# A change to a kernel

A Trainium2 kernel in Tile for eight cores. Each change is traced through the code before it is run; then its result is given, and at the end why.

## The reference

~~~python
import jax, jax.numpy as jnp
from jax import lax
import numpy as np
D_MODEL = 1024
BATCH = 1
SEQ = 512
DEPTH = 1
GLA_HEADS = 4
GLA_QK = D_MODEL // 2
GLA_V = D_MODEL
GLA_DK = GLA_QK // GLA_HEADS
GLA_DV = GLA_V // GLA_HEADS
GLA_LOWRANK = 16
GLA_LOGIT_NORM = 16.0
HGRN_EXPAND = 128
HGRN_HEADS = D_MODEL // HGRN_EXPAND
HGRN_K = D_MODEL
HGRN_V = D_MODEL
HGRN_DV = HGRN_V // HGRN_HEADS
D_FF = ((8 * D_MODEL // 3 + 255) // 256) * 256
CONV_W = 3
CHUNK = 64
EPS = 1e-6
IN_SIZES = (GLA_QK, GLA_QK, GLA_V, GLA_V, GLA_LOWRANK,
            HGRN_K, HGRN_K, HGRN_V, HGRN_V, D_MODEL, D_MODEL)
D_IN = sum(IN_SIZES)
kernel_name = "hybrid_gla_hgrn2_convffn_adaln"
def rmsnorm(x, w):
    x32 = x.astype(jnp.float32)
    return x32 * lax.rsqrt(jnp.mean(x32 * x32, axis=-1, keepdims=True) + EPS) * w.astype(jnp.float32)
def chunk_gated_linear_attn(q, k, v, log_g, scale):
    B, T, H, dk = q.shape
    dv = v.shape[-1]
    N = T // CHUNK
    def blk(t):
        return t.astype(jnp.float32).reshape(B, N, CHUNK, H, t.shape[-1]).transpose(0, 3, 1, 2, 4)
    q, k, v, log_g = blk(q) * scale, blk(k), blk(v), blk(log_g)
    b = jnp.cumsum(log_g, axis=3)
    b_ref = b[..., CHUNK // 2 - 1:CHUNK // 2, :]
    b_last = b[..., -1:, :]
    causal = jnp.tril(jnp.ones((CHUNK, CHUNK), dtype=bool))
    scores = jnp.einsum('bhnik,bhnjk->bhnij', q * jnp.exp(b - b_ref), k * jnp.exp(b_ref - b))
    scores = jnp.where(causal, scores, 0.0)
    o_intra = jnp.einsum('bhnij,bhnjv->bhniv', scores, v)
    chunk_state = jnp.einsum('bhnjk,bhnjv->bhnkv', k * jnp.exp(b_last - b), v)
    chunk_decay = jnp.exp(b_last[..., 0, :])
    def step(S, inp):
        d, u = inp
        return d[..., None] * S + u, S
    _, S_prev = lax.scan(step, jnp.zeros((B, H, dk, dv), jnp.float32),
                         (jnp.moveaxis(chunk_decay, 2, 0), jnp.moveaxis(chunk_state, 2, 0)))
    S_prev = jnp.moveaxis(S_prev, 0, 2)
    o_inter = jnp.einsum('bhnik,bhnkv->bhniv', q * jnp.exp(b), S_prev)
    return (o_intra + o_inter).transpose(0, 2, 3, 1, 4).reshape(B, T, H, dv)
def token_mixer(h, w_in, w_gk2, b_gk2, gla_norm_w, lb, hgrn_norm_w, w_out):
    B, T, _ = h.shape
    proj = h @ w_in
    idx = np.cumsum(np.array(IN_SIZES))[:-1].tolist()
    gq, gk, gv, gg, glr, hq, hf, hi, hg, ma, mb = jnp.split(proj, idx, axis=-1)
    def heads(t, n):
        return t.reshape(B, T, n, t.shape[-1] // n)
    log_alpha = jax.nn.log_sigmoid((glr @ w_gk2 + b_gk2).astype(jnp.float32)) / GLA_LOGIT_NORM
    o_a = chunk_gated_linear_attn(heads(gq, GLA_HEADS), heads(gk, GLA_HEADS), heads(gv, GLA_HEADS),
                                  heads(log_alpha, GLA_HEADS), GLA_DK ** -0.5)
    y_a = (rmsnorm(o_a, gla_norm_w) * jax.nn.silu(heads(gg, GLA_HEADS))).reshape(B, T, GLA_V)
    sf = jax.nn.sigmoid(hf.astype(jnp.float32))
    f = lb + (1.0 - lb) * sf
    key = (1.0 - lb) * jax.nn.sigmoid(-hf.astype(jnp.float32))
    o_b = chunk_gated_linear_attn(heads(jax.nn.silu(hq), HGRN_HEADS), heads(key, HGRN_HEADS),
                                  heads(hi, HGRN_HEADS), heads(jnp.log(f), HGRN_HEADS), HGRN_EXPAND ** -0.5)
    y_b = (rmsnorm(o_b, hgrn_norm_w) * jax.nn.silu(heads(hg, HGRN_HEADS))).reshape(B, T, HGRN_V)
    merged = jax.nn.sigmoid(ma) * y_a + jax.nn.sigmoid(mb) * y_b
    return merged @ w_out
def conv_ffn(h, w_up, conv_w, conv_b, w_down):
    u = h @ w_up
    u = lax.conv_general_dilated(u, conv_w[:, None, :].astype(u.dtype), window_strides=(1,),
                                 padding=[(CONV_W - 1, 0)],
                                 dimension_numbers=('NWC', 'WIO', 'NWC'),
                                 feature_group_count=2 * D_FF) + conv_b
    gate, up = jnp.split(u, 2, axis=-1)
    return (jax.nn.silu(gate) * up) @ w_down
def setup_float32(seed: int = 0) -> dict:
    key = jax.random.key(0)
    ks = jax.random.split(key, 20)
    def nrm(k, shape, scale):
        return jax.random.normal(k, shape, jnp.float32) * scale
    return {
        "x": nrm(ks[0], (BATCH, SEQ, D_MODEL), 1.0),
        "c": nrm(ks[1], (BATCH, D_MODEL), 1.0),
        "w_ada": nrm(ks[2], (DEPTH, D_MODEL, 6 * D_MODEL), 0.5 * D_MODEL ** -0.5),
        "b_ada": nrm(ks[3], (DEPTH, 6 * D_MODEL), 0.02),
        "norm_mix_w": 1.0 + nrm(ks[4], (DEPTH, D_MODEL), 0.02),
        "w_in": nrm(ks[5], (DEPTH, D_MODEL, D_IN), D_MODEL ** -0.5),
        "w_gk2": nrm(ks[6], (DEPTH, GLA_LOWRANK, GLA_QK), GLA_LOWRANK ** -0.5),
        "b_gk2": nrm(ks[7], (DEPTH, GLA_QK), 0.1),
        "gla_norm_w": 1.0 + nrm(ks[8], (DEPTH, GLA_DV), 0.02),
        "hgrn_lb": nrm(ks[9], (DEPTH + 1, HGRN_K), 0.1),
        "hgrn_norm_w": 1.0 + nrm(ks[10], (DEPTH, HGRN_DV), 0.02),
        "w_out": nrm(ks[11], (DEPTH, D_MODEL, D_MODEL), D_MODEL ** -0.5),
        "norm_ffn_w": 1.0 + nrm(ks[12], (DEPTH, D_MODEL), 0.02),
        "w_up": nrm(ks[13], (DEPTH, D_MODEL, 2 * D_FF), D_MODEL ** -0.5),
        "conv_w": nrm(ks[14], (DEPTH, CONV_W, 2 * D_FF), CONV_W ** -0.5),
        "conv_b": nrm(ks[15], (DEPTH, 2 * D_FF), 0.02),
        "w_down": nrm(ks[16], (DEPTH, D_FF, D_MODEL), D_FF ** -0.5),
        "final_norm_w": 1.0 + nrm(ks[17], (D_MODEL,), 0.02),
    }
def reference_float32(x, c, w_ada, b_ada, norm_mix_w, w_in, w_gk2, b_gk2, gla_norm_w, hgrn_lb,
              hgrn_norm_w, w_out, norm_ffn_w, w_up, conv_w, conv_b, w_down, final_norm_w):
    out_dtype = x.dtype
    lb_all = jnp.cumsum(jax.nn.softmax(hgrn_lb.astype(jnp.float32), axis=0), axis=0)
    c_act = jax.nn.silu(c.astype(jnp.float32))
    h_res = x
    for l in range(DEPTH):
        ada = c_act @ w_ada[l] + b_ada[l]
        sh_a, sc_a, g_a, sh_f, sc_f, g_f = [t[:, None, :] for t in jnp.split(ada, 6, axis=-1)]
        h = rmsnorm(h_res, norm_mix_w[l]) * (1.0 + sc_a) + sh_a
        h_res = h_res + g_a * token_mixer(h, w_in[l], w_gk2[l], b_gk2[l], gla_norm_w[l],
                                          lb_all[l], hgrn_norm_w[l], w_out[l])
        h = rmsnorm(h_res, norm_ffn_w[l]) * (1.0 + sc_f) + sh_f
        h_res = h_res + g_f * conv_ffn(h, w_up[l], conv_w[l], conv_b[l], w_down[l])
    return rmsnorm(h_res, final_norm_w).astype(out_dtype)
_drawn_inputs = setup_float32
def setup_float32(seed=0):
    import zlib
    import numpy as np
    out = dict(_drawn_inputs(seed))
    spreads = {}
    factors = {'b_ada': 2.736,
     'norm_mix_w': 8.0,
     'w_gk2': 2.728,
     'b_gk2': 8.0,
     'gla_norm_w': 27.145,
     'hgrn_lb': 8.0,
     'hgrn_norm_w': 22.985,
     'norm_ffn_w': 22.748,
     'conv_b': 21.99,
     'final_norm_w': 8.503}
    for name, (base, spread) in spreads.items():
        noise = np.random.default_rng([zlib.crc32(name.encode()), seed]).standard_normal(out[name].shape)
        drawn = base * np.exp(spread * noise) if base else spread * noise
        out[name] = __import__('jax').numpy.asarray(drawn.astype(out[name].dtype))
    for name, factor in factors.items():
        out[name] = (out[name] * factor).astype(out[name].dtype)
    return out
def setup_inputs():
    return {k: jnp.asarray(v).astype(jnp.bfloat16) for k, v in setup_float32(0).items()}
def reference(**inputs):
    out = reference_float32(**{k: v.astype(jnp.float32) for k, v in inputs.items()})
    return jax.tree.map(lambda v: v.astype(jnp.bfloat16), out)
~~~

## The kernel

This version passes the check below. Parts that the changes do not touch are left out, as marked.

~~~python
import numpy as np
import ml_dtypes
from concourse import mybir
import concourse.bass as bass
from concourse.alu_op_type import AluOpType as OP
BF = mybir.dt.bfloat16
F32 = mybir.dt.float32
ACT = mybir.ActivationFunctionType
AX = mybir.AxisListType
R8 = ("core_a", "core_b", "hbm")
R4 = ("core_a", "core_b")
EPS = 1e-6
OFF = dict(gq=0, gk=512, gv=1024, gg=2048, glr=3072, hq=3088, hf=4112, hi=5136, hg=6160, ma=7184, mb=8208)
def input_shard_spec():
    return {
# ... lines 16 to 18 left out
        "b_gk2": (None, R4),
        "gla_norm_w": (None, "hbm"),
        "hgrn_lb": (None, R8),
    }
def kernel(tc, ins, outs):
    nc = tc.nc
    v, s, g, te = nc.vector, nc.scalar, nc.gpsimd, nc.tensor
# ... lines 26 to 36 left out
    with tc.sbuf_pool(name="sb", bufs=1) as sb, tc.sbuf_pool(name="wk", bufs=1) as wk, \
            tc.psum_pool(name="ps", bufs=1) as ps, tc.manual_schedule(engines={mybir.EngineType.Activation, mybir.EngineType.SP}):
        def pj(name, shape=(128, 512), dt=F32):
            return ps.tile(list(shape), dt, name=name, tag="pj", bufs=3)
        def la(name, shape=(128, 512), dt=F32):
            return ps.tile(list(shape), dt, name=name, tag="la", bufs=2)
        def tl(name, shape, dt=F32, **kw):
            return sb.tile(list(shape), dt, name=name, **kw)
        def wt(name, shape, dt=F32, **kw):
            return wk.tile(list(shape), dt, name=name, **kw)
# ... lines 47 to 53 left out
        rowsA = tl("rowsA", (56, 128), BF)
        rowsB = tl("rowsB", (19, 128), BF)
        gt0 = tl("gt0", (1, 8))
        gt1 = tl("gt1", (1, 8))
        vec = tl("vec", (128, 80))
        cvr = tl("cvr", (8, 352), BF)
        cvv = tl("cvv", (128, 3, 8))
        ident = tl("ident", (128, 128), BF)
        mask = tl("mask", (128, 4, 64), mybir.dt.int16)
        rst = tl("rst", (128, 512))
        sel = tl("sel", (128, 8))
        wrow = tl("wrow", (128, 256), BF)
        one1024 = tl("one1024", (128, 128), BF)
        epsc = tl("epsc", (128, 1))
        wglr = tl("wglr", (128, 8, 32), BF)
        wgk0 = tl("wgk0", (16, 128), BF)
        wgs = tl("wgs", (128, 128), BF)
        whh = tl("whh", (128, 8, 2, 128), BF)
        wqk = tl("wqk", (128, 8, 2, 128), BF)
        wv = tl("wv", (128, 8, 2, 128), BF)
        wg = tl("wg", (128, 8, 4, 128), BF)
        wout = tl("wout", (128, 8, 1024), BF)
        wup = tl("wup", (128, 8, 2, 352), BF)
        adap = tl("adap", (128, 48))
        adag0 = tl("adag0", (128, 8, 16))
        adag1 = tl("adag1", (128, 8, 32))
        ada = tl("ada", (128, 48))
        ss = [tl(f"ss{h}", (128, 2, 2)) for h in range(NH)]
        ssg = [tl(f"ssg{h}", (128, 8, 2)) for h in range(NH)]
        merged = [tl(f"merged{h}", (128, 8, 32), BF) for h in range(NH)]
        mg = [tl(f"mg{h}", (128, 8, 32), BF) for h in range(NH)]
        h2 = [tl(f"h2{h}", (128, 8, 32), BF) for h in range(NH)]
        H2 = [tl(f"H2{h}", (128, 8, 8, 32), BF) for h in range(NH)]
        hres = tl("hres", (128, 8, 2, 32))
        act = [[tl(f"act{h}{j}", (128, TN), BF) for j in range(3)] for h in range(NH)]
        pd = [[tl(f"pd{h}{q}", (128, 8, 4, 32), BF) for q in range(2)] for h in range(NH)]
        rv = [[tl(f"rv{h}{q}", (128, 8, 4, 32), BF) for q in range(2)] for h in range(NH)]
        fin = [tl(f"fin{h}", (128, 256), BF) for h in range(NH)]
        allf = [tl(f"allf{h}", (128, 8, 256), BF) for h in range(NH)]
        fmod = tl("fmod", (128, 8))
        shared = [adag0, adag1] + ssg + mg + H2 + rv[0] + rv[1] + allf
        with tc.collective(replica_groups=[list(range(8))], shared_outs=[t[:] for t in shared], sems=len(shared)) as cc:
            semi = iter(cc.sems)
            def xchg(dst, src, **kw):
# ... lines 98 to 109 stand in the diff
                    v.tensor_scalar(t[:], t[:], c2, c3, op0=OP.add, op1=OP.mult)
                    v.tensor_tensor(y, y, t[:], op=OP.mult)
            D = nc.sync.dma_start
            GD = nc.gpsimd.dma_start
            gate_i = [0]
            def gate(dep):
                i = gate_i[0]
                gate_i[0] += 1
                D(out=gt1[0:1, i:i + 1], in_=dep)
            D(out=c_sb[:], in_=ins["c"].rearrange("o p -> p o"))
            D(out=wada[:, 0:2048], in_=ins["w_ada"][0, :, 0:2048])
            D(out=rowsA[0:48, :], in_=ins["b_ada"][0].rearrange("(k p) -> k p", p=128))
            D(out=rowsA[48:56, :], in_=ins["norm_mix_w"][0].rearrange("(k p) -> k p", p=128))
            xr = ins["x"][0].rearrange("(a p) d -> p a d", p=128)
            for a in range(4):
                D(out=x_sb[:, a, :], in_=xr[:, a, :])
            W = ins["w_in"][0].rearrange("(k p) c -> p k c", p=128)
            GD(out=ident[:], in_=ident_d[:])
# ... lines 128 to 137 stand in the diff
            v.memset(epsc[:], EPS)
            v.memset(wgs[:], 0.0)
            def warm(dep, n):
                pw = ps.tile([128, 512], F32, name="pw", tag="u", bufs=1)
                for _ in range(n):
                    te.matmul(pw[:], zz[:, 0:128], dep, start=True, stop=True)
            s.activation(c_act[:], c_sb[:], ACT.Silu)
            s.preload_act_table_set("natural_log_exp_and_others")
            rs = tl("rs", (128, 2, 4))
            lnx = tl("lnx", (128, 4))
            rstd = tl("rstd", (128, 4))
            pa = la("pa", (128, 16))
            for i in range(16):
                te.matmul(pa[:, i:i + 1], wada[:, i * 128:i * 128 + 128], c_act[:], start=True, stop=True)
            v.tensor_copy(adap[:, 0:16], pa[:])
            sm0 = next(semi)
            n0 = cc.remote_dma_broadcast_einops(adag0[:], adap[:, 0:16], remote_sem=sm0, repeat="R p f -> S p R f")
# ... lines 155 to 162 stand in the diff
                v.scalar_tensor_tensor(junk[:, 512:1024], x_sb[:, a, 512:1024], 1.0, x_sb[:, a, 512:1024], op0=OP.mult, op1=OP.mult,
                                       accum_out=rs[:, 1, a:a + 1])
                warm(x_sb[:, a, 0:512], 2)
            v.tensor_tensor(rs[:, 0, :], rs[:, 0, :], rs[:, 1, :], op=OP.add)
# ... lines 167 to 172 stand in the diff
            pv = la("pv", (128, 80), BF)
            te.transpose(pv[:, 0:56], rowsA[:], ident[0:56, 0:56])
            v.tensor_copy(vec[:, 0:56], pv[:, 0:56])
            v.tensor_reduce(ada[:, 0:16], adag0[:].rearrange("p r f -> p f r"), axis=AX.X, op=OP.add)
            v.tensor_tensor(ada[:, 0:16], ada[:, 0:16], vec[:, 0:16], op=OP.add)
            amod = tl("amod", (128, 8))
            v.scalar_tensor_tensor(amod[:], ada[:, 8:16], 1.0, vec[:, 48:56], op0=OP.add, op1=OP.mult)
            for k in range(8):
                pt = ps.tile([128, 512], F32, name="pt", tag=("pj", "o")[k % 2], bufs=(3, 2)[k % 2])
                for a in range(4):
                    te.matmul(pt[:, a * 128:a * 128 + 128], x_sb[:, a, k * 128:k * 128 + 128], dg[:, a, :], start=True, stop=True)
                if k % 2 == 0:
# ... lines 185 to 204 stand in the diff
            def wl(dst, n, off):
# ... lines 206 to 211 stand in the diff
            wl(wqk[:, :, 1, :], "gk", head)
            for i, n in enumerate(("gg", "hg", "ma", "mb")):
                wl(wg[:, :, i, :], n, own)
            D(out=mask[:].rearrange("p a c -> p (a c)"), in_=mask_d[:])
            D(out=sel[:], in_=sel_d[bass.ds(pid, 1), :].broadcast_to([128, 8]))
            D(out=wrow[:, 0:128], in_=ins["gla_norm_w"][:, :].broadcast_to([128, 128]))
            D(out=wrow[:, 128:256], in_=ins["hgrn_norm_w"][:, :].broadcast_to([128, 128]))
            for a in range(2):
                D(out=wada[:, 2048 + a * 2048:4096 + a * 2048], in_=ins["w_ada"][0, :, 2048 + a * 2048:4096 + a * 2048])
            wdn = tl("wdn", (128, 4, 1024), BF, tag="xw")
            D(out=cvr[0:6, :], in_=ins["conv_w"][0].rearrange("s (g c) -> (s g) c", g=2)[:, bass.ds(cof, 352)])
            D(out=cvr[6:8, :], in_=ins["conv_b"][0].rearrange("(g c) -> g c", g=2)[:, bass.ds(cof, 352)])
            for h in range(NH):
                D(out=xo[h * 32:h * 32 + 32, :], in_=ins["x"][0, bass.ds(pid * 32 + h * 256, 32), :])
            wor = ins["w_out"][0].rearrange("(k p) d -> p k d", p=128)
            for k in range(0, 8, 2):
                D(out=wout[:, k:k + 2, :], in_=wor[:, k:k + 2, :])
            wur = ins["w_up"][0].rearrange("(k p) (g c) -> p k g c", p=128, g=2)
            for k in range(0, 8, 2):
                for gi in range(2):
# ... lines 232 to 238 stand in the diff
            phf = pj("phf")
            proj(phf[:], whh[:, :, 1, :])
            pg = la("pg")
            for k in range(8):
                jj = k % 4
                te.matmul(pg[32 * jj:32 * jj + 32, :], wglr[:, k, :], hT[:, k, :], start=k < 4, stop=k >= 4, tile_position=(0, 32 * jj))
            glr = wt("glr", (128, 512), BF)
            v.tensor_copy(glr[:], pg[:])
            phq = pj("phq")
            proj(phq[:], whh[:, :, 0, :])
            pk = la("pk")
            te.matmul(pk[:], wgs[:], glr[:], start=True, stop=True)
            th = wt("th", (128, 512))
            qs = wt("qs", (128, 512), BF)
            s.activation(th[:], phf[:], ACT.Tanh, scale=0.5)
# ... lines 254 to 259 stand in the diff
            LG = wt("LG", (128, 2, 512))
            b = wt("b", (128, 2, 512))
            s.activation(LG[:, 1, :], th[:], ACT.Ln, bias=lbt[:, 3:4], scale=lbt[:, 2:3])
# ... lines 263 to 270 stand in the diff
                for a in range(2):
                    t0 = (a2 * 2 + a) * 128
                    for k in range(8):
                        te.matmul(pvv[:, a, :], hT[:, k, t0:t0 + 128], wv[:, k].rearrange("p g c -> p (g c)"), start=k == 0, stop=k == 7)
                s.activation(vv[:, a2 * 2:a2 * 2 + 2, :], pvv[:], ACT.Copy)
            pgq = ps.tile([128, 512], F32, name="pgq", tag="o", bufs=2)
# ... lines 277 to 284 stand in the diff
            kkf = wt("kkf", (128, 2, 512), BF)
# ... lines 286 to 297 stand in the diff
                bd = wt("bd", (128, 16, 32), bufs=2)
                v.tensor_tensor(bd[:], b4, b4[:, :, 15:16].broadcast_to([128, 16, 32]), op=OP.subtract)
                sm = wt("sm", (128, 48), bufs=2)
                g.tensor_copy(sm[:, 0:16], b4[:, :, 15])
                g.tensor_tensor(sm[:, 16:32].rearrange("p (n u) -> p n u", u=2),
# ... lines 303 to 324 stand in the diff
            def attn(h):
                oT = ps.tile([128, 2, 2, 128], F32, name="oT", tag="o", bufs=2)
                pkt = la("pkt", (128, 2, 2, 128), BF)
                for hd in (1, 0):
                    for a in range(2):
                        te.transpose(pkt[:, hd, a, :], kd[:, hd, h * 256 + a * 128:h * 256 + a * 128 + 128], ident[:])
                v.tensor_copy(kdT[:, :, 2 * h:2 * h + 2, :], pkt[:])
                psc = la("psc", (128, 2, 2, 64))
                for hd in (1, 0):
                    for c in range(4):
                        q0, gc = 64 * (c % 2), h * 4 + c
                        te.matmul(psc[q0:q0 + 64, hd, c // 2, 0:32], KK[:, hd, gc, 0:64], qq[:, hd, gc * 64:gc * 64 + 32], start=True, stop=True)
                        te.matmul(psc[q0:q0 + 64, hd, c // 2, 32:64], KK[:, hd, gc, 64:128], qq[:, hd, gc * 64 + 32:gc * 64 + 64], start=True, stop=True)
                sch = scm[:, h * 4:h * 4 + 4, :]
                for q0 in (0, 64):
                    v.copy_predicated(sch[q0:q0 + 64, :, q0:q0 + 64], mask[q0:q0 + 64], psc[q0:q0 + 64].rearrange("p a b c -> p (a b) c"))
                U = [ps.tile([128, 4, 128], F32, name="U", tag="u", bufs=1), la("U1", (128, 4, 128))]
                for hd in (1, 0):
                    for c in range(4):
                        q0, ga = 64 * (c % 2), h * 2 + c // 2
                        te.matmul(U[c % 2][:, hd * 2 + c // 2, :], kdT[q0:q0 + 64, hd, ga, :], vv[q0:q0 + 64, ga, hd * 128:hd * 128 + 128], start=True, stop=True)
                for c in range(4):
                    for hd in (1, 0):
                        q0, gc, a = 64 * (c % 2), h * 4 + c, c // 2
                        prev = S.get((hd, gc))
                        dst = oT[q0:q0 + 64, a, hd, :]
                        te.matmul(dst, sch[:, hd * 2 + a, q0:q0 + 64], vv[:, h * 2 + a, hd * 128:hd * 128 + 128], start=True, stop=prev is None)
                        if prev is not None:
                            te.matmul(dst, qe[:, hd, gc * 64:gc * 64 + 64], prev[:], start=False, stop=True)
                        if gc < 7:
                            nx = tl(f"S{hd}{gc + 1}", (128, 128), BF)
                            u_ = U[c % 2][:, hd * 2 + a, :]
                            if prev is None:
                                v.tensor_copy(nx[:], u_)
                            else:
                                v.scalar_tensor_tensor(nx[:], prev[:], ex[:, hd, 40 + gc:41 + gc], u_, op0=OP.mult, op1=OP.add)
                            S[(hd, gc + 1)] = nx
                return oT
            def gates(h):
                for a in (2 * h, 2 * h + 1):
                    pgt = pj("pgt")
                    for k in range(8):
                        te.matmul(pgt[:], hT[:, k, a * 128:a * 128 + 128], wg[:, k].rearrange("p g c -> p (g c)"), start=k == 0, stop=k == 7)
                    sg = wt("sg", (128, 256), BF, bufs=2)
                    tm = wt("tm", (128, 256), BF, bufs=2)
                    s.activation(sg[:], pgt[:, 0:256], ACT.Silu)
# ... lines 371 to 382 stand in the diff
                v.tensor_tensor(s8[:], ssg[h][:], sel[:].unsqueeze(2).broadcast_to([128, 8, 2]), op=OP.mult)
# ... lines 384 to 390 stand in the diff
                    m2 = wt("m2", (128, 128), BF, bufs=2)
                    v.scalar_tensor_tensor(m2[:], oT[:, a, 1, :], rr[:, 1, a:a + 1], G[:, h * 2 + a, 128:256], op0=OP.mult, op1=OP.mult)
                    v.scalar_tensor_tensor(m1[:], oT[:, a, 0, :], rr[:, 0, a:a + 1], G[:, h * 2 + a, 0:128], op0=OP.mult, op1=OP.mult)
                    v.tensor_tensor(m1[:], m1[:], m2[:], op=OP.add)
                    te.transpose(pm[:, a, :], m1[:], ident[:])
                v.tensor_copy(merged[h][:].rearrange("p r t -> p (r t)"), pm[:].rearrange("p a t -> p (a t)"))
# ... lines 397 to 408 stand in the diff
                px = la("px", (128, 8, 64), BF)
                for k in range(8):
                    te.transpose(px[:, k, :], xo[:, k * 128:k * 128 + 128], ident[0:64, 0:64])
                v.tensor_copy(xoT[:], px[:])
                pc = la("pc", (128, 3, 8), BF)
                for j, m in JM:
                    te.transpose(pc[0:m, j, :], cvr[:, j * 128:j * 128 + m], ident[0:8, 0:8])
                    v.tensor_copy(cvv[0:m, j, :], pc[0:m, j, :])
            def post(h):
                py = la("py", (128, 8, 32))
                for j in range(8):
                    for r in range(8):
                        te.matmul(py[:, j, :], wout[:, r, j * 128:j * 128 + 128], mg[h][:, r, :], start=r == 0, stop=r == 7)
                hr = hres[:, :, h, :]
                tmp = wt("tmp", (128, 8, 32), tag="y", bufs=2)
                v.tensor_tensor(tmp[:], py[:], bc8(ada[:, 16:24], 32), op=OP.mult)
                v.tensor_tensor(hr, tmp[:], xoT[:, :, h * 32:h * 32 + 32], op=OP.add)
                sq2 = wt("sq2", (128, 8, 32), BF, tag="sq3", bufs=2)
                s.activation(sq2[:], hr, ACT.Square)
                pq = la("pq", (128, 32))
                for j in range(8):
                    te.matmul(pq[:], one1024[:], sq2[:, j, :], start=j == 0, stop=j == 7)
                hA = wt("hA", (128, 8, 32), bufs=2)
                v.tensor_tensor(hA[:], hr, bc8(fmod[:], 32), op=OP.mult)
                l2 = wt("l2", (128, 32), bufs=2)
                r2 = wt("r2", (128, 32), bufs=2)
                v.tensor_scalar(l2[:], pq[:], EPS, None, op0=OP.add)
                rsqrt(r2[:], l2[:], (128, 32), "p")
                v.tensor_tensor(hA[:], hA[:], r2[:].unsqueeze(1).broadcast_to([128, 8, 32]), op=OP.mult)
                v.tensor_tensor(h2[h][:], hA[:], bc8(ada[:, 24:32], 32), op=OP.add)
                xchg(H2[h][:].rearrange("p r k t -> p r (k t)"), h2[h][:].rearrange("p k t -> p (k t)"), repeat="R p f -> S p R f")
            ub = {}
            def ffn(h, j):
                m = JM[j][1]
                pu = pj("pu", (128, 2, TN))
                for gi in range(2):
                    for k in range(8):
                        te.matmul(pu[0:m, gi, :], wup[:, k, gi, j * 128:j * 128 + m], H2[h][:, :, k, :], start=k == 0, stop=k == 7)
                u = tl(f"ub{h}{j}", (128, 2, TN + 2), BF)
                ub[(h, j)] = u
                if h == 0:
                    g.memset(u[0:m, :, 0:2], 0.0)
                else:
                    g.tensor_copy(u[0:m, :, 0:2], ub[(h - 1, j)][0:m, :, TN:TN + 2])
                s.activation(u[0:m, :, 2:TN + 2], pu[0:m], ACT.Copy)
                cas = []
                for gi in range(2):
                    w = [cvv[0:m, j, si * 2 + gi:si * 2 + gi + 1] for si in range(4)]
                    ca = wt("ca", (128, TN), BF, bufs=4)
                    s.activation(ca[0:m], pu[0:m, gi, :], ACT.Identity, bias=w[3], scale=w[2])
                    cas.append(ca)
                for gi in range(2):
                    w = [cvv[0:m, j, si * 2 + gi:si * 2 + gi + 1] for si in range(4)]
                    ca = cas[gi]
                    v.scalar_tensor_tensor(ca[0:m], u[0:m, gi, 1:TN + 1], w[1], ca[0:m], op0=OP.mult, op1=OP.add)
                    v.scalar_tensor_tensor(ca[0:m], u[0:m, gi, 0:TN], w[0], ca[0:m], op0=OP.mult, op1=OP.add)
                return cas
            def ffn_act(h, j, cas):
                m = JM[j][1]
                sl = wt("sl", (128, TN), BF, bufs=2)
                s.activation(sl[0:m], cas[0][0:m], ACT.Silu)
                v.tensor_tensor(act[h][j][0:m, :], sl[0:m], cas[1][0:m], op=OP.mult)
            pps = {}
            def down_mm(h, js):
                if (h, 0) not in pps:
                    for q, (tg, nb) in enumerate((("o", 2), ("o", 2), ("u", 1), ("pj", 3))):
                        pps[(h, q)] = ps.tile([128, 2, TN], F32, name="pp", tag=tg, bufs=nb)
                for j in js:
                    m = JM[j][1]
                    for q in range(4):
                        for i in range(2):
                            jd = q * 2 + i
                            te.matmul(pps[(h, q)][:, i, :], wdn[0:m, j, jd * 128:jd * 128 + 128], act[h][j][0:m, :],
                                      start=j == 0 and i == 0, stop=j == 2 and i == 1)
            def down_x(h):
                for q in range(4):
                    dst = pd[h][q // 2][:, :, (q % 2) * 2:(q % 2) * 2 + 2, :]
                    src = pps[(h, q)][:].rearrange("p i (r t) -> p r i t", r=8)
                    if q % 2:
                        v.tensor_copy(dst, src)
                    else:
                        s.activation(dst, src, ACT.Copy)
                    if q % 2:
                        xchg(rv[h][q // 2][:].rearrange("p r i t -> p r (i t)"), pd[h][q // 2][:].rearrange("p r i t -> p r (i t)"),
                             rearrange="R p S f -> S p R f")
            def final(h):
                py = la("pdn", (128, 8, 32))
                for q in range(2):
                    for r in range(8):
                        te.matmul(py[:, 4 * q:4 * q + 4, :], ident[:], rv[h][q][:, r, :, :], start=r == 0, stop=r == 7)
                y = wt("y", (128, 8, 32), bufs=2)
                sq3 = wt("sq3", (128, 8, 32), BF, bufs=2)
                hv = hres[:, :, h, :]
                for q in range(2):
                    sl_ = slice(4 * q, 4 * q + 4)
                    v.tensor_tensor(y[:, sl_], py[:, sl_], ada[:, 40 + 4 * q:44 + 4 * q].unsqueeze(2).broadcast_to([128, 4, 32]), op=OP.mult)
                    v.tensor_tensor(y[:, sl_], y[:, sl_], hv[:, sl_], op=OP.add)
                    s.activation(sq3[:, sl_], y[:, sl_], ACT.Square)
                pq = la("pq3", (128, 32))
                for j in range(8):
                    te.matmul(pq[:], one1024[:], sq3[:, j, :], start=j == 0, stop=j == 7)
                v.tensor_tensor(y[:], y[:], bc8(vec[:, 64:72], 32), op=OP.mult)
                l3 = wt("l2", (128, 32), bufs=2)
                r3 = wt("r2", (128, 32), bufs=2)
                v.tensor_scalar(l3[:], pq[:], EPS, None, op0=OP.add)
                rsqrt(r3[:], l3[:], (128, 32), "p")
                yb = wt("yb", (128, 8, 32), BF, bufs=2)
                v.tensor_tensor(yb[:], y[:], r3[:].unsqueeze(1).broadcast_to([128, 8, 32]), op=OP.mult)
                pf = la("pf", (128, 2, 128))
                for i in range(2):
                    for q in range(4):
                        te.matmul(pf[32 * q:32 * q + 32, i, :], yb[:, q * 2 + i, :], ident[:], start=True, stop=True, tile_position=(0, 32 * q))
                v.tensor_copy(fin[h][:], pf[:].rearrange("p i d -> p (i d)"))
# ... lines 522 to 531 stand in the diff
            post(0)
            post(1)
            c00 = ffn(0, 0)
            c01 = ffn(0, 1)
            ffn_act(0, 0, c00)
            c02 = ffn(0, 2)
            ffn_act(0, 1, c01)
            ffn_act(0, 2, c02)
            c10 = ffn(1, 0)
            down_mm(0, (0, 1, 2))
            ffn_act(1, 0, c10)
            down_x(0)
# ... lines 544 to 552 stand in the diff
~~~

## The check

Each version is built for the chip and then run in the instruction-level simulator with its race detector on. The run must end, and the outputs must be finite and agree with the reference within bounds. A version can fail by a data race, a semaphore race, a deadlock, NaN or inf, wrong values, a read of memory that it has not written, or a refusal by the build. The simulator fills memory that was never written with NaN and refuses most reads of bytes that still belong to an earlier tile. Tile gives a tile its slot at its first write; tiles of one tag take their slots in the order in which the code first writes them, while other ready work may be reordered; a deadlock over slots is found when the kernel is built.

## Change 1, to the kernel above

~~~diff
--- before.py
+++ after.py
@@ -98,12 +98,12 @@
                 sm = next(semi)
                 n = cc.remote_dma_broadcast_einops(dst, src, remote_sem=sm, **kw)
                 cc.wait_inc(sm, n, acquire=[dst])
-            def rsqrt(dst, x, shape, tag):
+            def rsqrt(dst, x, shape, tag, gain=1.0):
                 y = dst
                 t = wt("nt" + tag, shape, bufs=2)
                 I32 = mybir.dt.int32
                 v.tensor_scalar(y.bitcast(I32), x.bitcast(I32), -0.5, float(0x5F3759DF), op0=OP.mult, op1=OP.add)
-                for c1, c2, c3 in ((-10.0 / 3, 5.0, 0.375),):
+                for c1, c2, c3 in ((-10.0 / 3, 5.0, 0.375 * gain),):
                     v.tensor_tensor(t[:], y, y, op=OP.mult)
                     v.scalar_tensor_tensor(t[:], t[:], 1.0, x, op0=OP.mult, op1=OP.mult)
                     v.scalar_tensor_tensor(t[:], t[:], c1, t[:], op0=OP.add, op1=OP.mult)
@@ -128,10 +128,8 @@
             g.memset(wglr[:], 0.0)
             GD(out=wglr[:, :, 0:16], in_=W[:, :, OFF["glr"]:OFF["glr"] + 16])
             GD(out=wgk0[:], in_=ins["w_gk2"][0])
-            GD(out=rowsB[0:1, :], in_=ins["b_gk2"][:, :])
-            GD(out=rowsB[1:3, :], in_=ins["hgrn_lb"][:, :])
-            GD(out=rowsB[3:11, :], in_=ins["norm_ffn_w"][0].rearrange("(k p) -> k p", p=128))
-            GD(out=rowsB[11:19, :], in_=ins["final_norm_w"].rearrange("(k p) -> k p", p=128))
+            region = tc.manual_schedule(engines={mybir.EngineType.DVE, mybir.EngineType.Pool})
+            region.__enter__()
             zz = tl("zz", (128, 512), BF)
             v.memset(zz[:], 0.0)
             v.memset(one1024[:], 1.0 / 1024)
@@ -155,8 +153,6 @@
             g.tensor_copy(gt0[0:1, 0:1], adap[0:1, 0:1])
             gate(gt0[0:1, 0:1])
             cc.wait_inc(sm0, n0, acquire=[adag0[:]])
-            g.memset(rst[:], 1.0)
-            g.memset(rst[:].rearrange("p (n u) -> p n u", u=64)[:, :, 0], 0.0)
             for a in range(4):
                 junk = wt("junk", (128, 1024), BF, tag="bd", bufs=2)
                 s.activation(junk[:, 0:512], x_sb[:, a, 0:512], ACT.Square, accum_out=rs[:, 0, a:a + 1])
@@ -167,6 +163,12 @@
             s.activation(lnx[:], rs[:, 0, :], ACT.Ln, bias=epsc[:], scale=1.0 / 1024)
             s.activation(rstd[:], lnx[:], ACT.Exp, scale=-0.5)
             s.preload_act_table_set("silu_and_others")
+            g.memset(rst[:], 1.0)
+            g.memset(rst[:].rearrange("p (n u) -> p n u", u=64)[:, :, 0], 0.0)
+            KK = wt("KK", (128, 2, 8, 128), BF)
+            scm = wt("scm", (128, 8, 128), BF)
+            g.memset(KK[:, :, :, 32:64], 0.0)
+            g.memset(scm[:], 0.0)
             dg = tl("dg", (128, 4, 128), BF)
             for a in range(4):
                 v.tensor_scalar(dg[:, a, :], ident[:], rstd[:, a:a + 1], None, op0=OP.mult)
@@ -185,20 +187,6 @@
                     v.tensor_scalar(hT[:, k, :], pt[:], amod[:, k:k + 1], ada[:, k:k + 1], op0=OP.mult, op1=OP.add)
                 else:
                     s.activation(hT[:, k, :], pt[:], ACT.Identity, bias=ada[:, k:k + 1], scale=amod[:, k:k + 1])
-            pvb = la("pvb", (128, 20), BF)
-            te.transpose(pvb[:, 0:19], rowsB[:], ident[0:19, 0:19])
-            v.tensor_copy(vec[:, 72:75], pvb[:, 0:3])
-            v.tensor_copy(vec[:, 56:72], pvb[:, 3:19])
-            lbt = tl("lbt", (128, 6))
-            v.tensor_tensor(lbt[:, 0:1], vec[:, 73:74], vec[:, 74:75], op=OP.subtract)
-            s.activation(lbt[:, 1:2], lbt[:, 0:1], ACT.Tanh, scale=0.5)
-            v.tensor_scalar(lbt[:, 2:3], lbt[:, 1:2], -0.25, 0.25, op0=OP.mult, op1=OP.add)
-            v.tensor_scalar(lbt[:, 3:4], lbt[:, 1:2], 0.25, 0.75, op0=OP.mult, op1=OP.add)
-            v.tensor_scalar(lbt[:, 4:5], lbt[:, 1:2], 0.25, -0.25, op0=OP.mult, op1=OP.add)
-            bgk = tl("bgk", (128, 1))
-            v.tensor_scalar(bgk[:], vec[:, 72:73], 1.0 / 16, None, op0=OP.mult)
-            for j in range(4):
-                v.tensor_scalar(wgs[32 * j:32 * j + 16, :], wgk0[:], 1.0 / 16, None, op0=OP.mult)
             head = (pid // 2) * 128
             own = pid * 128
             cof = pid * 352
@@ -206,6 +194,10 @@
                 D(out=dst, in_=W[:, :, bass.ds(OFF[n] + off, 128)])
             wl(whh[:, :, 1, :], "hf", own)
             wl(whh[:, :, 0, :], "hq", own)
+            D(out=rowsB[0:1, :], in_=ins["b_gk2"][:, :])
+            D(out=rowsB[1:3, :], in_=ins["hgrn_lb"][:, :])
+            D(out=rowsB[3:11, :], in_=ins["norm_ffn_w"][0].rearrange("(k p) -> k p", p=128))
+            D(out=rowsB[11:19, :], in_=ins["final_norm_w"].rearrange("(k p) -> k p", p=128))
             wl(wv[:, :, 0, :], "gv", own)
             wl(wv[:, :, 1, :], "hi", own)
             wl(wqk[:, :, 0, :], "gq", head)
@@ -232,7 +224,20 @@
                     D(out=wup[:, k:k + 2, gi, :], in_=wur[:, k:k + 2, gi, bass.ds(cof, 352)])
             D(out=wdn[:, 0:2, :], in_=ins["w_down"][0, bass.ds(cof, 256), :].rearrange("(j p) d -> p j d", p=128))
             D(out=wdn[0:96, 2, :], in_=ins["w_down"][0, bass.ds(cof + 256, 96), :])
-            v.tensor_scalar(wrow[:], wrow[:], 0.5, None, op0=OP.mult)
+            pvb = la("pvb", (128, 20), BF)
+            te.transpose(pvb[:, 0:19], rowsB[:], ident[0:19, 0:19])
+            v.tensor_copy(vec[:, 72:75], pvb[:, 0:3])
+            v.tensor_copy(vec[:, 56:72], pvb[:, 3:19])
+            lbt = tl("lbt", (128, 6))
+            v.tensor_tensor(lbt[:, 0:1], vec[:, 73:74], vec[:, 74:75], op=OP.subtract)
+            s.activation(lbt[:, 1:2], lbt[:, 0:1], ACT.Tanh, scale=0.5)
+            v.tensor_scalar(lbt[:, 2:3], lbt[:, 1:2], -0.25, 0.25, op0=OP.mult, op1=OP.add)
+            v.tensor_scalar(lbt[:, 3:4], lbt[:, 1:2], 0.25, 0.75, op0=OP.mult, op1=OP.add)
+            v.tensor_scalar(lbt[:, 4:5], lbt[:, 1:2], 0.25, -0.25, op0=OP.mult, op1=OP.add)
+            bgk = tl("bgk", (128, 1))
+            v.tensor_scalar(bgk[:], vec[:, 72:73], 1.0 / 16, None, op0=OP.mult)
+            for j in range(4):
+                v.tensor_scalar(wgs[32 * j:32 * j + 16, :], wgk0[:], 1.0 / 16, None, op0=OP.mult)
             def proj(dst, w):
                 for k in range(8):
                     te.matmul(dst, w[:, k, :], hT[:, k, :], start=k == 0, stop=k == 7)
@@ -254,6 +259,8 @@
             ab = wt("ab", (128, 512))
             mn = wt("mn", (128, 512))
             s.activation(ab[:], pk[:], ACT.Abs, bias=bgk[:])
+            key = wt("key", (128, 512), BF)
+            v.tensor_scalar(key[:], th[:], lbt[:, 4:5], lbt[:, 2:3], op0=OP.mult, op1=OP.add)
             v.tensor_scalar(mn[:], pk[:], bgk[:], 0.0, op0=OP.add, op1=OP.min)
             s.activation(qs[:], phq[:], ACT.Silu)
             s.preload_act_table_set("natural_log_exp_and_others")
@@ -263,8 +270,6 @@
             v.tensor_tensor_scan(b[:, 1, :], rst[:], LG[:, 1, :], 0.0, op0=OP.mult, op1=OP.add)
             s.activation(ab[:], ab[:], ACT.Exp, scale=-16.0)
             s.activation(ab[:], ab[:], ACT.Ln, bias=1.0)
-            v.scalar_tensor_tensor(LG[:, 0, :], ab[:], -1.0 / 16, mn[:], op0=OP.mult, op1=OP.add)
-            v.tensor_tensor_scan(b[:, 0, :], rst[:], LG[:, 0, :], 0.0, op0=OP.mult, op1=OP.add)
             vv = wt("vv", (128, 4, 256), BF)
             for a2 in range(2):
                 pvv = pj("pvv", (128, 2, 256))
@@ -277,8 +282,6 @@
             proj(pgq[:], wqk[:, :, 0, :])
             pgk = ps.tile([128, 512], F32, name="pgk", tag="o", bufs=2)
             proj(pgk[:], wqk[:, :, 1, :])
-            key = wt("key", (128, 512), BF)
-            v.tensor_scalar(key[:], th[:], lbt[:, 4:5], lbt[:, 2:3], op0=OP.mult, op1=OP.add)
             e1 = wt("e1", (128, 2, 512), BF)
             e2 = wt("e2", (128, 2, 512), BF)
             qq = wt("qq", (128, 2, 512), BF)
@@ -286,12 +289,8 @@
             qe = wt("qe", (128, 2, 512), BF)
             kd = wt("kd", (128, 2, 512), BF)
             ex = wt("ex", (128, 2, 48))
-            KK = wt("KK", (128, 2, 8, 128), BF)
-            scm = wt("scm", (128, 8, 128), BF)
-            g.memset(KK[:, :, :, 32:64], 0.0)
-            g.memset(scm[:], 0.0)
             sc_ = 128.0 ** -0.5
-            for hd in (1, 0):
+            def decay(hd):
                 bh = b[:, hd, :]
                 b4 = bh.rearrange("p (n u) -> p n u", u=32)
                 bc = bh.rearrange("p (n u) -> p n u", u=64)
@@ -303,22 +302,30 @@
                                 bc[:, :, 63:64].broadcast_to([128, 8, 2]), bc[:, :, 15:48:32], op=OP.subtract)
                 g.tensor_tensor(sm[:, 32:40], bc[:, :, 47], bc[:, :, 15], op=OP.subtract)
                 g.tensor_copy(sm[:, 40:48], bc[:, :, 63])
+                bdf = bd[:].rearrange("p n u -> p (n u)")
+                s.activation(e2[:, hd, :], bdf, ACT.Exp, scale=-1.0)
+                s.activation(e1[:, hd, :], bdf, ACT.Exp)
+                s.activation(ex[:, hd, :], sm[:], ACT.Exp)
+            def scaled(hd):
                 e1h, e2h = e1[:, hd, :], e2[:, hd, :]
-                bdf = bd[:].rearrange("p n u -> p (n u)")
-                s.activation(e1h, bdf, ACT.Exp)
-                s.activation(e2h, bdf, ACT.Exp, scale=-1.0)
-                s.activation(ex[:, hd, :], sm[:], ACT.Exp)
-                v.scalar_tensor_tensor(qq[:, hd, :], (qs if hd else pgq)[:], sc_, e1h, op0=OP.mult, op1=OP.mult)
                 v.tensor_tensor(kkf[:, hd, :], (key if hd else pgk)[:], e2h, op=OP.mult)
                 kk4 = kkf[:, hd, :].rearrange("p (n u) -> p n u", u=64)
                 g.tensor_copy(KK[:, hd, :, 0:32], kk4[:, :, 0:32])
                 g.tensor_copy(KK[:, hd, :, 96:128], kk4[:, :, 32:64])
+                v.scalar_tensor_tensor(qq[:, hd, :], (qs if hd else pgq)[:], sc_, e1h, op0=OP.mult, op1=OP.mult)
                 v.tensor_tensor(KK[:, hd, :, 64:96], kk4[:, :, 0:32], ex[:, hd, 32:40].unsqueeze(2).broadcast_to([128, 8, 32]), op=OP.mult)
                 v.tensor_tensor(kd[:, hd, :].rearrange("p (n u) -> p n u", u=32), kkf[:, hd, :].rearrange("p (n u) -> p n u", u=32),
                                 ex[:, hd, 16:32].unsqueeze(2).broadcast_to([128, 16, 32]), op=OP.mult)
                 v.tensor_tensor(qe[:, hd, :].rearrange("p (n u) -> p n u", u=32), qq[:, hd, :].rearrange("p (n u) -> p n u", u=32),
                                 ex[:, hd, 0:16].unsqueeze(2).broadcast_to([128, 16, 32]), op=OP.mult)
+            decay(1)
+            v.scalar_tensor_tensor(LG[:, 0, :], ab[:], -1.0 / 16, mn[:], op0=OP.mult, op1=OP.add)
+            v.tensor_tensor_scan(b[:, 0, :], rst[:], LG[:, 0, :], 0.0, op0=OP.mult, op1=OP.add)
+            decay(0)
             s.preload_act_table_set("silu_and_others")
+            scaled(1)
+            scaled(0)
+            region.__exit__(None, None, None)
             S = {}
             kdT = wt("kdT", (128, 2, 4, 128), BF)
             G = wt("G", (128, 4, 256), BF)
@@ -371,12 +378,13 @@
                     s.activation(tm[:], pgt[:, 256:512], ACT.Tanh, scale=0.5)
                     g.tensor_tensor(sg[:], sg[:], wrow[:], op=OP.mult)
                     v.scalar_tensor_tensor(G[:, a, :], tm[:], 1.0, sg[:], op0=OP.add, op1=OP.mult)
-            def merge(h, oT):
+            def stats(h, oT):
                 for hd in (0, 1):
                     for a in range(2):
                         jq = wt("jq", (128, 128), BF, bufs=2)
                         s.activation(jq[:], oT[:, a, hd, :], ACT.Square, accum_out=ss[h][:, hd, a:a + 1])
                 xchg(ssg[h][:], ss[h][:, 0, :], repeat="R p f -> S p R f")
+            def merge(h, oT):
                 sx = wt("sx", (128, 2, 2), bufs=2)
                 s8 = wt("s8", (128, 8, 2), bufs=2)
                 rr = wt("rr", (128, 2, 2), bufs=2)
@@ -384,7 +392,7 @@
                 v.tensor_reduce(sx[:, 0, :], s8[:].rearrange("p r f -> p f r"), axis=AX.X, op=OP.add)
                 v.tensor_scalar(sx[:, 0, :], sx[:, 0, :], EPS, None, op0=OP.add)
                 v.tensor_scalar(sx[:, 1, :], ss[h][:, 1, :], 1.0 / 128, EPS, op0=OP.mult, op1=OP.add)
-                rsqrt(rr[:].rearrange("p h a -> p (h a)"), sx[:].rearrange("p h a -> p (h a)"), (128, 4), "m")
+                rsqrt(rr[:].rearrange("p h a -> p (h a)"), sx[:].rearrange("p h a -> p (h a)"), (128, 4), "m", gain=0.5)
                 pm = la("pm", (128, 2, 128), BF)
                 for a in range(2):
                     m1 = wt("m1", (128, 128), BF, bufs=2)
@@ -397,12 +405,13 @@
                 xchg(mg[h][:], merged[h][:], rearrange="R p S t -> S p R t")
             def bc8(ap, n):
                 return ap.unsqueeze(2).broadcast_to([128, 8, n])
-            def ada2():
+            def ada2_send():
                 pb = la("pb", (128, 32))
                 for i in range(32):
                     te.matmul(pb[:, i:i + 1], wada[:, 2048 + i * 128:2048 + i * 128 + 128], c_act[:], start=True, stop=True)
                 v.tensor_copy(adap[:, 16:48], pb[:])
                 xchg(adag1[:], adap[:, 16:48], repeat="R p f -> S p R f")
+            def ada2():
                 v.tensor_reduce(ada[:, 16:48], adag1[:].rearrange("p r f -> p f r"), axis=AX.X, op=OP.add)
                 v.tensor_tensor(ada[:, 16:48], ada[:, 16:48], vec[:, 16:48], op=OP.add)
                 v.scalar_tensor_tensor(fmod[:], ada[:, 32:40], 1.0, vec[:, 56:64], op0=OP.add, op1=OP.mult)
@@ -522,10 +531,13 @@
                 xchg(allf[h][:], fin[h][:], repeat="R p f -> S p R f")
                 for q in range(4):
                     D(out=out[0, h * 256:h * 256 + 256, q * 256:q * 256 + 256].rearrange("(r t) d -> t r d", r=8), in_=allf[h][32 * q:32 * q + 32, :, :])
+            ada2_send()
             o0 = attn(0)
+            gates(0)
+            stats(0, o0)
             o1 = attn(1)
-            gates(0)
             gates(1)
+            stats(1, o1)
             ada2()
             merge(0, o0)
             merge(1, o1)
@@ -544,9 +556,8 @@
             c11 = ffn(1, 1)
             c12 = ffn(1, 2)
             ffn_act(1, 1, c11)
+            ffn_act(1, 2, c12)
+            down_mm(1, (0, 1, 2))
+            down_x(1)
             final(0)
-            down_mm(1, (0, 1))
-            ffn_act(1, 2, c12)
-            down_mm(1, (2,))
-            down_x(1)
             final(1)
~~~

### Trace

1. Hunks in order.
   - `rsqrt` gains `gain`, multiplying `c3`.
   - The `rowsB` loads leave the Pool queue. A second `manual_schedule` region for DVE and Pool opens before `zz`.
   - The `rst` memsets move down; `KK` and `scm` get tiles and memsets there.
   - The `pvb`/`lbt`/`bgk`/`wgs` block (tag `la`) moves below the loads.
   - `rowsB` loads go to SP after `hq`.
   - `wrow *= 0.5` is removed.
   - `key` moves before `mn`.
   - The `LG[:,0]` and `b[:,0]` lines move behind `decay(1)`.
   - The `hd` loop splits into `decay` and `scaled`; the region then exits.
   - `merge` splits into `stats` and `merge` with `gain=0.5`. `ada2` splits into `ada2_send` and `ada2`.
   - The driver order changes: `ada2_send` comes first, `gates(0)` and `stats(0)` precede `attn(1)`, and the tail runs `down_x(1)` before `final(0)`.

2. Does the gain equal the removed halving? In `rsqrt`, with r = y·y·x, the last lines give y·(r²−(10/3)r+5)·0.375·gain. At r=1 that is y·2.6667·0.375 = y, so `gain=0.5` gives y/2. `gates` builds `G = (tm+1)*sg*wrow`, which needs 0.5 because sigmoid is (1+tanh)/2. `m1` and `m2` multiply `oT` by `rr[:,0,a]` or `rr[:,1,a]`, and all four columns of `rr` came through the gained call. Both halves of `wrow` lost the factor and both halves of `rr` gained it. The calls tagged "p" keep 1.0. The values agree.

3. Who fills `rowsB` before its transpose? Four loads write rows 0, 1–2, 3–10 and 11–18, which is all 19 rows. `te.transpose(pvb[:, 0:19], rowsB[:], ...)` stands after them in the code, so Tile records the dependency. SP is in order: `gate`, `whh` twice, `rowsB`, `wv`, and so on. Can SP stall ahead of `rowsB` on something that needs `rowsB`? The gate needs `gt0`, copied from `adap`, which needs `pa`, `wada` and `c_act`. None of those needs `rowsB`. The `wdn` load, tag `xw`, may wait for an older tile of that tag (its line is left out), but it is queued after `rowsB`. No cycle is found here.

4. What does the DVE region order do? The order is the memsets, `adap`, the four `junk` accumulations, the `rs` sum, `dg`, `vec`, `ada`, `amod`, even-k `hT`, the `pvb` copies, `lbt`, `bgk`, `wgs`, `glr`, `key`, `mn`, `b[:,1]`, `bd` of `decay(1)`, `LG[:,0]`, `b[:,0]`, `bd` of `decay(0)`, `scaled(1)`, `scaled(0)`. Each needs only lines printed earlier. `lbt[:,2:3]` waits for the ACT Tanh, which is behind the odd-k `hT` activations on ACT; those need `pt`, which TensorE writes from `x_sb` and `dg`, and `amod`; `dg` and `amod` are already earlier on DVE. `key` reads `th` and `lbt`, both written above. No backward wait appears.

5. Pool order is the `gt0` copy, the exchange calls, `rst` twice, the `KK` and `scm` memsets, the `sm` lines of `decay(1)` then `decay(0)`, and the `KK` copies of `scaled`. `sm` for `hd=0` needs the DVE scan of `b[:,0]`, which needs `mn` and `ab`; neither needs later Pool work. The adag0 wait follows the broadcast in every core's code, so every core sends before it waits, whichever engine carries it.

6. Slots by tag. `la` (2): `pa`, `pv`, `pvb`, `pg`, `pk`, `pb`, `pkt`, `psc`, `U1`. `pvb` ends with two DVE copies that stand before `glr`. `pk` is read by `ab` and `mn`. `pb` is released by the `adap[:,16:48]` copy, independent of attention. `o` (2): odd `pt`, then `pgq` and `pgk`, both live until `scaled(0)`, then `oT` for h=0 and h=1, live until `merge`. Two live at most. `bd` (2): four `junk`, then `bd(1)` and `bd(0)`, read by ACT Exps that precede any reuse. `pj` (3): `phf`, `phq`, two `pvv`, then `pgt`; each is drained by ACT soon after. `sm` also has two slots. All hold.

7. ACT is in program order. The sequence is `ab` Exp and Ln, `vv` copies, `e2`, `e1`, `ex` for `hd=1`, then for `hd=0`, then the silu preload. `ex(0)` waits for Pool `sm` and DVE `b[:,0]`, whose inputs `ab` and `mn` are finished earlier on ACT and DVE. Tables: Exp stays before the preload; `scaled` has no ACT work. Closed.

8. Does `KK` have every byte? The memset covers columns 32:64; `scaled` writes 0:32 and 96:128 on Pool and 64:96 on DVE, for both `hd` and all eight chunks. `psc` reads 0:64 and 64:128, so every byte has a writer. `scm` is cleared whole before `copy_predicated` writes its two diagonal blocks. `rst` is complete before either scan. Splitting the loop keeps `e1h`, `e2h` and `kk4` defined inside `scaled`, and `bc`, `b4`, `bdf` inside `decay`.

9. Operand legality. Moved Pool operations touch SBUF only; the Trainium skill's PSUM page bars Pool from PSUM, and none of them reads it. `qq` and `kkf` for `hd=0` have one PSUM tensor input each (`pgq`, `pgk`), within the limit of one for VectorE.

10. Exchanges. The count is adag0 1, adag1 1, `ssg` 2, `mg` 2, `H2` 2, `rv` 4, `allf` 2, which is 14; `shared` has 2+2+2+2+4+2 = 14. `stats` and `ada2_send` only change the order in which semaphores are drawn, identically on all cores. Does `merge` still follow its data? `ssg[h]` is acquired in `stats(h)`, and `ss[h][:,1,:]` is written there. `adag1` is acquired in `ada2_send`, before the reduce in `ada2`. `fmod` reads `vec[:,56:64]`, copied from `pvb` long before.

11. Tail. `ffn_act(1,2)` fills `act[1][2]` before `down_mm(1, (0,1,2))`. With `start` at j=0, i=0 and `stop` at j=2, i=1, the group runs without a break. `pp` for h=1 takes `o`, `o`, `u`, `pj` after `down_x(0)` drained h=0. The `ca` slots (4) hold `c11` and `c12`. `final(0)` afterwards reads only `rv[0]`. An in-order wait for `rv[1]` ahead of it is met, since each core sends `rv[1]` without needing `final(0)`.

12. The nested region enters inside the ACT/SP region and exits before it, in last-in order; how the builder treats nesting is not printed. That is the remaining uncertainty. The riskiest new access is the `pvb` transpose of SP-loaded `rowsB`, closed by the four loads standing ahead of it in code and ahead of `wdn` on SP. No fault was found, so the forecast is that the version passes.

Verdict before the run: it passes the check (chance of passing: 83 in 100).

### Result

The version passed the check.

## Why change 1 passed

A near version produced NaN or inf:

~~~text
concourse.bass_interp.WorkerFailure: Worker process crashed during simulation: 1 (exit code 1), 7 (exit code 1)
Worker 1 raised bass_rust.NonfiniteError: pvb_316 has 384 nan elements, 100%
(The other workers' errors are in this exception's `raised`, and on stderr.)
~~~

From that version to this one:

~~~diff
--- before.py
+++ after.py
@@ -188,18 +188,4 @@
                 else:
                     s.activation(hT[:, k, :], pt[:], ACT.Identity, bias=ada[:, k:k + 1], scale=amod[:, k:k + 1])
-            pvb = la("pvb", (128, 20), BF)
-            te.transpose(pvb[:, 0:19], rowsB[:], ident[0:19, 0:19])
-            v.tensor_copy(vec[:, 72:75], pvb[:, 0:3])
-            v.tensor_copy(vec[:, 56:72], pvb[:, 3:19])
-            lbt = tl("lbt", (128, 6))
-            v.tensor_tensor(lbt[:, 0:1], vec[:, 73:74], vec[:, 74:75], op=OP.subtract)
-            s.activation(lbt[:, 1:2], lbt[:, 0:1], ACT.Tanh, scale=0.5)
-            v.tensor_scalar(lbt[:, 2:3], lbt[:, 1:2], -0.25, 0.25, op0=OP.mult, op1=OP.add)
-            v.tensor_scalar(lbt[:, 3:4], lbt[:, 1:2], 0.25, 0.75, op0=OP.mult, op1=OP.add)
-            v.tensor_scalar(lbt[:, 4:5], lbt[:, 1:2], 0.25, -0.25, op0=OP.mult, op1=OP.add)
-            bgk = tl("bgk", (128, 1))
-            v.tensor_scalar(bgk[:], vec[:, 72:73], 1.0 / 16, None, op0=OP.mult)
-            for j in range(4):
-                v.tensor_scalar(wgs[32 * j:32 * j + 16, :], wgk0[:], 1.0 / 16, None, op0=OP.mult)
             head = (pid // 2) * 128
             own = pid * 128
@@ -239,4 +225,18 @@
             D(out=wdn[:, 0:2, :], in_=ins["w_down"][0, bass.ds(cof, 256), :].rearrange("(j p) d -> p j d", p=128))
             D(out=wdn[0:96, 2, :], in_=ins["w_down"][0, bass.ds(cof + 256, 96), :])
+            pvb = la("pvb", (128, 20), BF)
+            te.transpose(pvb[:, 0:19], rowsB[:], ident[0:19, 0:19])
+            v.tensor_copy(vec[:, 72:75], pvb[:, 0:3])
+            v.tensor_copy(vec[:, 56:72], pvb[:, 3:19])
+            lbt = tl("lbt", (128, 6))
+            v.tensor_tensor(lbt[:, 0:1], vec[:, 73:74], vec[:, 74:75], op=OP.subtract)
+            s.activation(lbt[:, 1:2], lbt[:, 0:1], ACT.Tanh, scale=0.5)
+            v.tensor_scalar(lbt[:, 2:3], lbt[:, 1:2], -0.25, 0.25, op0=OP.mult, op1=OP.add)
+            v.tensor_scalar(lbt[:, 3:4], lbt[:, 1:2], 0.25, 0.75, op0=OP.mult, op1=OP.add)
+            v.tensor_scalar(lbt[:, 4:5], lbt[:, 1:2], 0.25, -0.25, op0=OP.mult, op1=OP.add)
+            bgk = tl("bgk", (128, 1))
+            v.tensor_scalar(bgk[:], vec[:, 72:73], 1.0 / 16, None, op0=OP.mult)
+            for j in range(4):
+                v.tensor_scalar(wgs[32 * j:32 * j + 16, :], wgk0[:], 1.0 / 16, None, op0=OP.mult)
             def proj(dst, w):
                 for k in range(8):
~~~

The near version broke at the `pvb` block. Change 1 moves the four `rowsB` loads from Pool (`GD`) to SP, behind `wl(whh[:, :, 0, :], "hq", own)`. Tile records a dependency only on writes traced earlier, so a reader written above its loads reads bytes nobody has written.

The near version shows this. It kept `te.transpose(pvb[:, 0:19], rowsB[:], ident[0:19, 0:19])` right after the `hT` loop, above the new loads. The transpose took unwritten `rowsB`, which the simulator fills with NaN, and the run stopped with `pvb_316 has 384 nan elements, 100%`. 384 is 128 × 3, the size of `pvb[:, 0:3]`, so the reporting access is likely the first copy, `v.tensor_copy(vec[:, 72:75], pvb[:, 0:3])`.

The passing version puts the whole block after the last `wdn` load, so all 19 rows (1+2+8+8) have an earlier writer. Its consumers still follow it: `lbt`, `bgk` and `wgs` come before `te.matmul(pk[:], wgs[:], glr[:], ...)`, the Abs with `bgk` and `key`.

The moved halving also holds: `wrow` scales both terms of `merged`, and `gain=0.5` scales all four columns of `rr`.

The rule comes from the message and the check's statement on NaN fill.

On a chip. No chip run of this version is shown, and a pass in the simulator leaves that open.

The trace in hindsight. Step 3 decided it: it asked who fills `rowsB` before the transpose and counted 19 rows, the very order the near version broke.

Step 6's "Two live at most" for tag `o` is true, but its list stops short: `pps` draws two more `o` tiles per half, two at a time, as step 11 says. Its list of `la` tiles also omits `py`, `pq`, `px`, `pc`, `pm`, `pdn`, `pq3` and `pf`. Its `pj` list omits the even-k `pt`, `pu` and one `pp` per half, and of these the even-k `pt` and the `pp` are drained by DVE, not ACT.

Step 5 is wrong on the exchange. The adag0 broadcast stands before the `gt0` copy in the code, not after it. `cc.wait_inc` is no item of the Pool order: by default it executes nothing and holds no engine, and later accesses to `adag0`, such as the DVE reduce into `ada`, wait for the count. For the same reason no in-order wait for `rv[1]` stands ahead of `final(0)`, as step 11 allows for.

Step 10 stands: the `rv` sends are printed in `down_x` and the `allf` send in the diff's context, only the value of `NH` is left out, and 14 against 14 recounts correctly with `NH` at 2.

The result settles the doubt in step 12: the build accepted the nested `manual_schedule`. It also settles the `xw` doubt in step 3.

To carry over. When loads of a tile move to another queue and further down the code, check that every reader of that tile is written below the moved loads, since a reader above them has no writer to depend on.
